# A change to a kernel

A Trainium2 kernel in raw Bass. Each change is traced through the code before it is run; then its result is given, and at the end why.

## The inputs

From the reference program:

~~~python
D_MODEL = 2048
BATCH = 1
SEQ = 512
DEPTH = 1
HEAD_DIM = 64
DIFF_HEADS = D_MODEL // 4 // (2 * HEAD_DIM)
FOX_HEADS = D_MODEL // 4 // HEAD_DIM
NSA_HEADS = D_MODEL // 2 // HEAD_DIM
NSA_GROUPS = 4
NSA_HPG = NSA_HEADS // NSA_GROUPS
CMP_BLOCK = 32
CMP_STRIDE = 16
CMP_HIDDEN = 256
SEL_BLOCK = 64
SEL_TOPK = 16
WINDOW = 512
QBLK = 128
NUM_BUCKETS = 32
MAX_DISTANCE = 128
N_GROUPS = 8
EXPERTS_PER_GROUP = 8
N_EXPERTS = N_GROUPS * EXPERTS_PER_GROUP
TOP_K_EXPERTS = 2
D_EXPERT = D_MODEL // 8
MOE_CHUNK = 128
RMS_EPS = 1e-6
NEG_INF = -1e30
SEL_FORCE = 1e4
D_IN = sum(SPLIT_SIZES)
D_MIX = DIFF_HEADS * 2 * HEAD_DIM + FOX_HEADS * HEAD_DIM + NSA_HEADS * HEAD_DIM
kernel_name = "hybrid_diff_fox_nsa_hmoe"
_drawn_inputs = setup_inputs
def setup_inputs(seed: int = 0) -> dict:
    key = jax.random.key(seed)
    ks = jax.random.split(key, 24)
    def nrm(k, shape, scale):
        return jax.random.normal(k, shape, jnp.float32) * scale
    return {
        "x": nrm(ks[0], (BATCH, SEQ, D_MODEL), 1.0),
        "ln1": 1.0 + nrm(ks[1], (DEPTH, D_MODEL), 0.02),
        "w_in": nrm(ks[2], (DEPTH, D_MODEL, D_IN), D_MODEL ** -0.5),
        "diff_lambda": nrm(ks[3], (DEPTH, 4, HEAD_DIM), 0.1),
        "diff_subln": 1.0 + nrm(ks[4], (DEPTH, 2 * HEAD_DIM), 0.02),
        "fox_bf": 1.0 + 3.0 * jax.random.uniform(ks[5], (DEPTH, FOX_HEADS), jnp.float32),
        "cmp_pos_k": nrm(ks[6], (DEPTH, CMP_BLOCK, HEAD_DIM), 0.1),
        "cmp_w1_k": nrm(ks[7], (DEPTH, CMP_BLOCK * HEAD_DIM, CMP_HIDDEN), (CMP_BLOCK * HEAD_DIM) ** -0.5),
        "cmp_w2_k": nrm(ks[8], (DEPTH, CMP_HIDDEN, HEAD_DIM), CMP_HIDDEN ** -0.5),
        "cmp_pos_v": nrm(ks[9], (DEPTH, CMP_BLOCK, HEAD_DIM), 0.1),
        "cmp_w1_v": nrm(ks[10], (DEPTH, CMP_BLOCK * HEAD_DIM, CMP_HIDDEN), (CMP_BLOCK * HEAD_DIM) ** -0.5),
        "cmp_w2_v": nrm(ks[11], (DEPTH, CMP_HIDDEN, HEAD_DIM), CMP_HIDDEN ** -0.5),
        "t5_table": nrm(ks[12], (NUM_BUCKETS, DIFF_HEADS + NSA_HEADS), 0.5),
        "w_out": nrm(ks[13], (DEPTH, D_MIX, D_MODEL), D_MIX ** -0.5),
        "ln2": 1.0 + nrm(ks[14], (DEPTH, D_MODEL), 0.02),
        "router_group_w": nrm(ks[15], (DEPTH, D_MODEL, N_GROUPS), D_MODEL ** -0.5),
        "router_group_b": nrm(ks[16], (DEPTH, N_GROUPS), 0.01),
        "router_expert_w": nrm(ks[17], (DEPTH, D_MODEL, N_EXPERTS), D_MODEL ** -0.5),
        "router_expert_b": nrm(ks[18], (DEPTH, N_EXPERTS), 0.01),
        "w_gate": nrm(ks[19], (DEPTH, N_EXPERTS, D_MODEL, D_EXPERT), D_MODEL ** -0.5),
        "w_up": nrm(ks[20], (DEPTH, N_EXPERTS, D_MODEL, D_EXPERT), D_MODEL ** -0.5),
        "w_down": nrm(ks[21], (DEPTH, N_EXPERTS, D_EXPERT, D_MODEL), D_EXPERT ** -0.5),
        "ln_f": 1.0 + nrm(ks[22], (D_MODEL,), 0.02),
    }
def setup_inputs(seed=0):
    import zlib
    import numpy as np
    out = dict(_drawn_inputs(seed))
    spreads = {}
    factors = {'diff_lambda': 8.0,
     'diff_subln': 13.616,
     'cmp_pos_k': 42.181,
     'router_group_b': 16.552,
     'router_expert_b': 27.818,
     'ln_f': 7.974,
     'cmp_w1_k': 2.998,
     'cmp_w2_k': 2.75,
     'cmp_pos_v': 4.65,
     'ln2': 5.193}
    for name, (base, spread) in spreads.items():
        noise = np.random.default_rng([zlib.crc32(name.encode()), seed]).standard_normal(out[name].shape)
        drawn = base * np.exp(spread * noise) if base else spread * noise
        out[name] = __import__('jax').numpy.asarray(drawn.astype(out[name].dtype))
    for name, factor in factors.items():
        out[name] = (out[name] * factor).astype(out[name].dtype)
    return out
~~~

## The kernel

This version passes the check below. Parts that the changes do not touch are left out, as marked.

~~~python
import math
from contextlib import ExitStack
import numpy as np
import concourse.bass as bass
from concourse import mybir
F32 = mybir.dt.float32
F32R = mybir.dt.float32r
BF16 = mybir.dt.bfloat16
I32 = mybir.dt.int32
U32 = mybir.dt.uint32
ALU = mybir.AluOpType
ACT = mybir.ActivationFunctionType
# ... lines 13 to 15 left out
T = 512
NT = T // P
KT = D // P
# ... lines 19 to 36 left out
D_EXPERT = D // 8
# ... lines 38 to 47 left out
CAP = 64
# ... lines 49 to 57 left out
C_RANK = C_IOTA + CAP
# ... lines 59 to 71 left out
ALL = [(g, kind, HEADS[g][1], pr, qb) for g in range(len(HEADS)) for kind, pr, qb in STEPS[HEADS[g][0]]]
START = [[step[0] for step in ALL].index(g) for g in range(len(HEADS))] + [len(ALL)]
FOX0, NSA0 = START[UNITS], START[2 * UNITS]
LOOK = 3
# ... lines 76 to 112 left out
def fillings():
    out = [([], []) for _ in range(len(ALL))]
    for g in range(len(HEADS) - 1):
        lo, hi = max(START[g] - LOOK, 0), START[g + 1] - LOOK
        slots = [(n, half) for n in range(lo, hi) for half in range(2 if len(STEPS[HEADS[g][0]]) == NT else 1)]
# ... lines 118 to 128 left out
        places, at = len(slots) - turns, 0
        for j, i in enumerate(tiles):
            parts = (j + 1) * places // len(tiles) - j * places // len(tiles)
            assert parts > 0
            for a in range(parts):
                n, half = slots[at]
                out[n][half].append((i, a * KT // parts, (a + 1) * KT // parts, False))
                at += 1
            if COLUMNS[i][1] == "v":
                n, half = slots[at]
                out[n][half].append((i, KT, KT, True))
                at += 1
        assert at == len(slots)
# ... lines 142 to 149 left out
def split_parts():
    places = [(n, half) for n in range(len(ALL)) for half in range(2)]
    begins, ends = {}, {}
    for z, (n, half) in enumerate(places):
        for tile, lo, hi, turns in FILL[n][half]:
            if lo == 0:
                begins[tile] = z
            if lo < hi == KT or turns:
                ends[tile] = z
    out = {place: [] for place in places}
    for i in range(SPLIT_V, ALL_TILES):
        window = [z for z in range(ends[i - 2] + (2 if COLUMNS[i - 2][1] == "k" else 1), begins[i]) if places[z][0] < NSA0 or places[z][1] == 1]
        window = window[:-1] if len(window) > 3 else window
        for part in range(4):
            out[places[window[part * len(window) // 4]]].append((i, part))
    return out
SPLIT_V = FIRST[9] + 1
SPLITS = split_parts()
OUT_V = ALL_TILES + NT + 1
for a in range(NT + 1):
    for part in range(4):
        step = OUT_FIRST - LOOK * 2 + part if a == 0 else OUT_FIRST + NT * (a - 1) + min(part, 2)
        SPLITS[step, 1].append((ALL_TILES + a, part))
PASSES = T // CAP
PER = PER_GROUP
SLOTS = 6
CHUNKS = 3 * E_ALL
ONCE = (SLOTS,)
# ... lines 178 to 184 stand in the diff
    return max((i for i in range(j) if turn[i] == turn[j]), default=None)
assert 2 * CAP == P and CHUNKS % SLOTS == 0 and PER % 2 == 0
LOAD_ORDER = [(0, 0), (0, 1)] + [load for e in range(1, E_ALL - 2) for load in ((e, 0), (e, 1), (e - 1, 2))]
LOAD_ORDER += [(E_ALL - 3, 2)] + [(e, kind) for e in range(E_ALL - 2, E_ALL) for kind in range(3)]
LOAD_PLACE = {load: n for n, load in enumerate(LOAD_ORDER)}
QUARTERED = ((9, 10), (11, 12))
def slot_of(n):
    return None if n in ONCE else n if n < SLOTS else (n - len(ONCE)) % FAST_SLOTS
def loads_before(n):
    return sum(signals_of(i) for i in range(n) if slot_of(i) == slot_of(n))
def signals_of(n):
    return 4 if any(n in pair for pair in QUARTERED) else 1
def user_before(n):
    return LOAD_ORDER[max(i for i in range(n) if slot_of(i) == slot_of(n))]
assert [user_before(n) for pair in QUARTERED for n in pair] == [(e, kind) for e in range(2) for kind in range(2)]
PIECES = (CHUNKS - 6, CHUNKS - 5, CHUNKS - 3, CHUNKS - 2)
SLOT_LOADS = [sum(signals_of(i) for i in range(CHUNKS - 1) if slot_of(i) == s and i not in PIECES) for s in range(FAST_SLOTS)]
assert [LOAD_ORDER[n] for n in PIECES] == [(e, kind) for e in range(E_ALL - 2, E_ALL) for kind in range(2)]
OUT_OF_RANGE = 4096
def constants():
# ... lines 205 to 228 left out
    c[:, C_IOTA:C_RANK] = np.arange(CAP)
    c[:, C_RANK:C_TOK] = rank
    c[:, C_TOK:C_ROWS] = t.T
    c[:, C_ROWS:] = np.where(rank < CAP, rank, -5000.0)
# ... lines 233 to 263 left out
def hybrid_block_moe_kernel(nc, x_in, ln1, w_in, diff_lambda, diff_subln, fox_bf, cmp_pos_k, cmp_w1_k,
# ... lines 265 to 267 left out
    with ExitStack() as ctx:
# ... lines 269 to 277 left out
        KB = 256
        X0, HT0, MIX0, RING0, AT0, END = 0, 32 * KB, 64 * KB, 96 * KB, 128 * KB, 188 * KB
        arena, rounded = {}, {}
        for name, a, b in (("x", X0, HT0), ("ht", HT0, MIX0), ("mix", MIX0, RING0), ("ring", RING0, AT0), ("at", AT0, END)):
# ... lines 282 to 284 left out
        def region(at, *shape, memory=arena):
            n = int(np.prod(shape))
            (a, whole), = [(a, t) for (a, b), t in memory.items() if a <= at and at + n <= b]
            flat = whole[:, at - a:at - a + n]
# ... lines 289 to 312 left out
        q_live = [[region(AT0 + at * KB, T) for at in (10, 16)], [region(AT0 + at * KB, T) for at in (20, 24)]]
        k_live = [[region(AT0 + at * KB, T) for at in (12, 18)], [region(AT0 + at * KB, T) for at in (22, 26)]]
        v_live = [region(AT0 + at * KB, NT, P) for at in (14, 28, 30)]
# ... lines 316 to 322 left out
        xT = region(HT0, 2, KT, HALF)
# ... lines 324 to 327 left out
        pick = region(RING0 + 28 * KB, PER * CAP)
# ... lines 329 to 348 left out
        at = [0]
        def tiny(*shape):
            n = int(np.prod(shape))
            a = small[:, at[0]:at[0] + n]
            at[0] += n
# ... lines 354 to 381 left out
        ln2_sb = tiny(KT)
# ... lines 383 to 406 left out
        row_hot = region(AT0, NT, P)
        slot_hot = region(AT0 + 2 * KB, 2, NT, CAP)
        y_low = region(AT0, 2, T, memory=rounded)
        spread = [region(AT0 + 4 * KB + KB // 2 + k * P, P, memory=rounded) for k in range(2)]
        logits = region(AT0 + 4 * KB + KB // 2, NT, N_GROUPS + E_ALL)
        tops = region(AT0 + 5 * KB + 3 * KB // 4, 2, NT, E_ALL)
        top1, top2 = tops[:, 0], tops[:, 1]
        marks = region(AT0 + 7 * KB + 3 * KB // 4, 2, NT, 2 * E_ALL)
        e_log = region(RING0 + 24 * KB, NT, E_ALL)
        cand = region(RING0 + 25 * KB, NT, E_ALL)
        cand2 = region(RING0 + 25 * KB, 2, NT, E_ALL)
        slots1 = region(RING0 + 27 * KB, NT, E_ALL)
        strip_sb = region(AT0 + 4 * KB, STRIP)
        negc_sb = region(AT0 + 6 * KB, T)
        banks = psum("banks", [P, 8, T])
        S = banks[:, 0:4, :].rearrange("p (a b) t -> p a b t", a=2)
        PT = banks[:, 4:6, :]
        O = banks[:, 6, :].rearrange("p (a b c) -> p a b c", a=2, b=2)
# ... lines 425 to 431 stand in the diff
        def ends_all(c, g, e8):
            return isinstance(c, int) and isinstance(g, int) and (g, e8) == (N_GROUPS - 1, PER - 1)
        def in_pieces(c, g, e8):
            return isinstance(c, int) and isinstance(g, int) and g == N_GROUPS - 1 and e8 >= PER - 2
        def fast(c):
            return isinstance(c, int)
        def picks_ahead(c, g):
            return g * 2 * KT + (FIRST_MORE * KT if g else 0) if fast(c) else (c * N_GROUPS + g) * KT + N_GROUPS * KT + FIRST_MORE * KT
        def copies_ahead(c, g):
            return g * KT + (FIRST_MORE * KT // 2 if g else 0) if fast(c) else ((c * N_GROUPS + g) * (KT // 2) + N_GROUPS * KT // 2
                                                                               + FIRST_MORE * KT // 2)
        def half_after(g, h):
            return h * (KT // 2) + (FIRST_MORE * KT // 2 if h and not g else 0)
        def begins_all(c, g):
            return isinstance(c, int) and isinstance(g, int) and g == 0
        unit0 = {FIRST[0] + 1: S[:, 0, 0, :], FIRST[0] + 2: S[:, 1, 0, :]}
        lam_tmp = sb("lam_tmp", [P, 2, HD])
        g_tmp = sb("g_tmp", [P, 6, NT, N_GROUPS])
# ... lines 450 to 501 left out
        rstd_copied, own_slots, pick_ready, picked = (sem("rstd_copied"), sem("own_slots"),
                                                           sem("pick_ready"), sem("picked"))
        xT_a, xT_v = sem("xT_a"), sem("xT_v")
# ... lines 505 to 539 left out
        def _(sp):
            smalls = [
# ... lines 542 to 552 left out
                (ln2_sb, ln2[0].rearrange("(p k) -> p k", k=KT)),
            ]
            assert len(smalls) == N_SMALLS
            def load(n):
                if n >= RING:
                    sp.wait_ge(projected, n - RING + 1)
                at = 0
                for col, width in COLUMNS[n][2]:
                    sp.dma_start(ring[n % RING][:, :, at:at + width], w_cols[:, :, col:col + width])\
                      .then_inc(landed[n % RING], 16)
                    at += width
# ... lines 564 to 610 left out
            def load_quarters(pair):
                for k in range(4):
                    part = slice(k * KT // 4 * D_EXPERT, (k + 1) * KT // 4 * D_EXPERT)
                    for n in pair:
# ... lines 615 to 621 left out
                        sp.dma_start(chunk[s][:, part], sources[kind][:, e, part]).then_inc(ex_in[s], 16)
# ... lines 623 to 672 left out
            def load_pieces(pair):
                for k in range(4):
                    part = slice(k * KT // 4 * D_EXPERT, (k + 1) * KT // 4 * D_EXPERT)
                    for n in pair:
# ... lines 677 to 679 left out
                        sp.dma_start(chunk[slot_of(n)][:, part], sources[kind][:, e, part]).then_inc(piece_in[e - E_ALL + 2][k], 16)
# ... lines 681 to 702 left out
            with sp.If(most > CAP):
# ... lines 704 to 713 left out
        def _(pool):
# ... lines 715 to 725 left out
            def gather(c, g, i, b):
# ... lines 727 to 729 left out
                if begins_all(c, g):
# ... lines 731 to 734 left out
                if begins_all(c, g):
# ... lines 736 to 762 left out
            with pool.If(most > CAP):
# ... lines 764 to 768 left out
        def _(pe):
            mm = nc.tensor.matmul
# ... lines 771 to 783 left out
            def project_half(tokens, lo, hi):
                for k in range(lo, hi):
                    for i, (w, h) in enumerate(((w_high[0], hT_high), (w_low[0], hT_high), (w_high[0], hT_low))):
                        ins = mm(PJ[0:MISC, tokens], w[:, k, 0:MISC], h[:, k, tokens],
# ... lines 788 to 800 left out
            def project(n, out, lo, hi, width=P):
                if lo == 0 and n < SPLIT_V:
                    pe.wait_ge(w_split, n + 1)
                elif lo == 0:
                    pe.wait_ge(w_split_v, n - SPLIT_V + 1)
                high, low = w_high[n % 2], w_low[n % RING]
                for k in range(lo, hi):
                    for i, (w, h) in enumerate(((high, hT_high), (low, hT_high), (high, hT_low))):
                        ins = mm(out, w[:, k, 0:width], h[:, k, :], start=k == 0 and i == 0, stop=k == KT - 1 and i == 2)
                if hi == KT:
                    ins.then_inc(projected, 1)
            def project_unit(n, lo, hi):
                if lo == 0:
# ... lines 814 to 816 left out
                project(n, PJ[:], lo, hi)
# ... lines 818 to 827 left out
            mm(Oflat[0:T5_HEADS, 0:STRIP], tab_sb[:], consts[0:BUCKETS + 1, C_BUCKET:C_BUCKET + STRIP],
# ... lines 829 to 840 left out
            for t in range(NT):
                for i in range(t + 1):
                    ins = mm(PT[:, 0, t * FOX_HEADS:(t + 1) * FOX_HEADS], tri[:, 3 * P:4 * P] if i == t else ones,
# ... lines 844 to 848 left out
            for a in range(4):
                kv, half = a // 2, a % 2
                for k in range(KT):
                    ins = mm(H[:, a, :], w1[kv][:, k, half * P:(half + 1) * P],
# ... lines 853 to 861 left out
            for half in range(2):
                ins = mm(Oflat[:, 0:GROUPS * N_CMP], w2k_sb[:, half, :, :].rearrange("p a d -> p (a d)"),
                         gl_h[:, 0, half, :], start=half == 0, stop=half == 1)
            for g in range(GROUPS):
                for half in range(2):
                    ins = mm(Oflat[0:N_CMP, P + g * HD:P + (g + 1) * HD], gl_h[:, 1, half, g * N_CMP:(g + 1) * N_CMP],
# ... lines 868 to 871 left out
            def scores(n):
# ... lines 873 to 879 left out
                for half in range(2):
                    rows = slice(half * HD, (half + 1) * HD)
                    cols = slice(qb * P, (qb + 1) * P)
                    if kind == "cmp":
                        for p2 in range(2):
                            ins = mm(S[:, par, half, p2 * CMP_PAD:(p2 + 1) * CMP_PAD], q[p2][rows, cols],
                                     kcT[rows, u, :], start=True, stop=True)
                    elif kind != "both":
                        W = (qb + 1) * P
                        ins = mm(S[:, par, half, 0:W], q[pr][rows, cols], keys[kind == "win"][rows, 0:W],
                                 start=True, stop=True)
                if kind == "both":
                    W = (qb + 1) * P
                    for win in range(2):
                        for half in range(2):
                            rows = slice(half * HD, (half + 1) * HD)
                            ins = mm(S[:, par, half, win * W:(win + 1) * W], q[pr][rows, cols], keys[win][rows, 0:W],
# ... lines 897 to 912 left out
            def values(n):
# ... lines 914 to 923 left out
                if kind == "diff":
                    for kb in range(qb + 1):
                        ins = mm(O[:, par, 0, :], pT[:, 0, kb * P:(kb + 1) * P], v[:, kb, :],
                                 start=kb == 0, stop=kb == qb)
                else:
                    if kind in ("slc", "both"):
                        mm(O[:, pr, 0, :], vblk[:, u, pr * P:(pr + 1) * P], cmp_pT, start=True, stop=False)
                    blocks = [(part, kb) for part in (("slc", "win") if kind == "both" else (kind,)) for kb in range(qb + 1)]
                    for j, (part, kb) in enumerate(blocks):
                        for half in range(2):
                            rows = slice(half * HD, (half + 1) * HD)
                            cols = {"fox": rows, "slc": slice(0, HD), "win": slice(HD, P)}[part]
                            o = O[rows, par if kind == "fox" else pr, 0, :]
                            ins = mm(o, v[:, kb, cols], pT[:, half, j * P:(j + 1) * P],
                                     start=kind == "fox" and kb == 0, stop=part != "slc" and kb == qb)
                ins.then_inc(outs_ready, 1)
            def fill(n, half):
                for tile, lo, hi, turns in filling(n, half):
                    if lo < hi:
                        project_unit(tile, lo, hi)
# ... lines 944 to 948 left out
            def out_products(out, n, t, first, last):
                c, (w_hi, w_lo) = OUT_LIST[n - ALL_TILES][1], piece(n)
                for i in range(4):
                    for k, (a, b) in enumerate(((mixT_high_r, w_hi), (mixT_high_r, w_lo), (mixT_low_r, w_hi))):
                        ins = mm(out, a[:, 4 * c + i, t * P:(t + 1) * P], b[:, i, :],
# ... lines 954 to 974 left out
            for n in range(ALL_STEPS):
# ... lines 976 to 978 left out
                filled = any(lo < hi for _, lo, hi, _ in filling(n, 0))
# ... lines 980 to 1030 left out
            def add_logits(t):
                pe.wait_ge(x2_copied, 4 * t + 4)
                for k in range(KT):
                    ins = mm(PJ[:, t * R:(t + 1) * R], hT[:, k, t * P:(t + 1) * P], rw_sb[:, k, :],
# ... lines 1035 to 1042 left out
            def place_rows(c):
                pe.wait_ge(row_hot_ready, c + 1)
                fence(c)
                for t in range(NT):
                    ins = mm(acc[:, 2, 0:2 * N_GROUPS], row_hot[:, t, :], placed[:, t, :], start=t == 0, stop=t == NT - 1)
                ins.then_inc(rows_ready2, 1)
            def place_slots(c):
                pe.wait_ge(slots1_ready, c + 1)
                fence(c)
                for t in range(NT):
                    ins = mm(acc[:, 0, 0:E_ALL], row_hot[:, t, :], slots1[:, t, :], start=t == 0, stop=t == NT - 1)
                ins.then_inc(slots_ready, 1)
            def place_marks(c):
                pe.wait_ge(marks_ready, c + 1)
                fence(c)
                for j in range(2 * NT):
                    for side in range(2):
                        ins = mm(acc[side * CAP:(side + 1) * CAP, 1, 0:2 * E_ALL], slot_hot[:, j // NT, j % NT, :],
                                 marks[:, j // NT, j % NT, :], start=j == 0, stop=j == 2 * NT - 1)
                ins.then_inc(spread_ready, 1)
            def keep_busy(n):
                for k in range(n):
                    mm(Oflat[:, 0:P], hT[:, k % (KT // 2), 0:P], ident, start=True, stop=True)
            keep_busy(8)
            pe.wait_ge(group_ready, 1)
            for t in range(NT):
                for i in range(t + 1):
                    ins = mm(acc[:, 3, t * N_GROUPS:(t + 1) * N_GROUPS], before_b[:] if i == t else ones_b[:],
                             group_hot[:, i, :], start=i == 0, stop=i == t)
            for i in range(NT):
                ins = mm(acc[:, 3, NT * N_GROUPS:(NT + 1) * N_GROUPS], ones_b[:], group_hot[:, i, :],
# ... lines 1074 to 1076 left out
            place_rows(0)
            keep_busy(11)
            pe.wait_ge(chosen_ready, 1)
            for t in range(NT):
                for i in range(t + 1):
                    ins = mm(PT[:, 1, t * E_ALL:(t + 1) * E_ALL], before_b[:] if i == t else ones_b[:],
                             chosen[:, i, :], start=i == 0, stop=i == t)
            for i in range(NT):
                ins = mm(PT[:, 0, 0:E_ALL], ones_b[:], chosen[:, i, :], start=i == 0, stop=i == NT - 1)
            ins.then_inc(ranks_ready, 1)
            keep_busy(4)
            place_slots(0)
            keep_busy(6)
            first_rows = xg[0].rearrange("r (p k) -> r k p", k=KT)
            def pick_first(part, j):
                lo, hi = FIRST_PARTS[part]
                if j == 0:
                    pe.wait_ge(first_picks, part + 1)
# ... lines 1095 to 1104 stand in the diff
                if not h:
                    pe.wait_ge(xg_in[g % 2], g // 2 * 16 + 16)
                for j in range(KT):
                    if j == TURN4.index(0):
                        pe.wait_ge(hid_done, g * PER + PER // 2 * h)
                    if j == TURN4.index(2):
                        pe.wait_ge(y_v, 2 * (g * PER + PER // 2 * h - 1) - 1)
                    if j == TURN4.index(3):
                        pe.wait_ge(y_v, 2 * (g * PER + PER // 2 * h - 1))
                    i = last_user(TURN4, j)
                    if i is not None:
                        pe.wait_ge(xT_v if i % 2 else xT_a, copies_ahead(0, g) + half_after(g, h) + i // 2 + 1)
                    slots = pick[:, h * HALF:(h + 1) * HALF]
                    mm(whole_banks[TURN4[j]][:, 0:HALF], rows[:, j, :], slots, start=True, stop=True).then_inc(picked, 1)
            def pick_rows(c, g, i, b, first):
                done = c * N_GROUPS + g
                place = first_banks if first else whole_banks
                pe.wait_ge(pick_ready, done + 1)
# ... lines 1123 to 1126 left out
                for j in range(KT):
# ... lines 1128 to 1131 left out
                    at = last_user(TURN4, j)
                    if at is not None:
                        pe.wait_ge(xT_v if at % 2 else xT_a, copies_ahead(c, g) + (at // 2 + 1))
                    fence(c, g)
                    mm(place[TURN4[j]], rows[:, j, :], pick, start=True, stop=True).then_inc(picked, 1)
            def chunk_landed(c, g, e8, kind):
                slot = (3 * e8 + kind) % SLOTS
                before = (c - 1) * (CHUNKS // SLOTS) + g * (3 * PER // SLOTS) + (SLOT_LOADS[slot] + (3 * e8 + kind) // SLOTS)
                if isinstance(c, int):
                    n = LOAD_PLACE[g * PER + e8, kind]
                    if n in ONCE:
                        pe.wait_ge(once_in, 32)
                        return [part[:, k * D_EXPERT:(k + 1) * D_EXPERT] for part in second_gate for k in range(KT // 2)]
# ... lines 1145 to 1150 left out
            def spread_result(c, g, e8):
# ... lines 1152 to 1155 left out
                for m in range(2):
                    pe.wait_ge(y_v, e * 2 + (m + 1))
                    fence(c, g)
                    for part in (y_high, y_low):
                        for side in range(2):
                            rows = slice(side * CAP, (side + 1) * CAP)
                            ins = mm(acc[:, 2 * m + side, :], spread[e8 % 2][rows, :], part[rows, m, :],
                                     start=e8 == 0 and part is y_high, stop=e8 == PER - 1 and part is y_low)
# ... lines 1164 to 1166 left out
            def gate_up(c, g, e8):
# ... lines 1168 to 1174 left out
                if begins_all(c, g) and any(e8 * CAP == lo for lo, _ in FIRST_PARTS[1:]):
                    picks, done = -1, KT // 2
                if e8 == 0 and not fast(c):
                    pe.wait_ge(xT_a, done + 8)
                    pe.wait_ge(xT_v, done + 8)
                if picks is not None and (g or e8 >= PER // 2):
                    i = max(j for j in range(KT) if TURN4[j] == 1)
                    pe.wait_ge(xT_v if i % 2 else xT_a, done + i // 2 + 1)
                fence(c, g)
                def root_of_slots():
                    for i in range(PER):
                        ins = mm(place[0:CAP, RSTD + i * N_GROUPS:RSTD + (i + 1) * N_GROUPS], pick[:, i * CAP:(i + 1) * CAP],
                                 row_rstd, start=True, stop=True)
                    return ins
                if e8 == 0 and not begins_all(c, g):
                    root_of_slots()
                for j in range(KT):
                    if picks is not None:
# ... lines 1193 to 1200 stand in the diff
                    if begins_all(c, g) and e8 < len(QUARTERED) and j % 4 == 3 and j < KT - 1:
                        ins.then_inc(quarter_used, 1)
                if e8 == 0 and begins_all(c, g):
                    pe.wait_ge(pick_ready, 1)
                    ins = root_of_slots()
                ins.then_inc(gu_done, 1)
            def turn_hidden(c, g, e8):
                pe.wait_ge(hid_done, c * E_ALL + g * PER + e8 + 1)
                fence(c, g)
                for j in range(2):
                    ins = nc.tensor.transpose(gu_bank[e8 % 2][:, D_EXPERT + j * CAP:D_EXPERT + (j + 1) * CAP],
                                              hid[0:CAP, j:D_EXPERT:2], ident[0:CAP, 0:CAP])
                ins.then_inc(hid_transposed, 1)
            def down_product(c, g, e8):
                e = c * E_ALL + g * PER + e8
                down = chunk_landed(c, g, e8, 2)
                pe.wait_ge(hidT_done, e + 1)
                pe.wait_ge(y_v, e * 2)
                fence(c, g)
                for m in range(2):
                    if ends_all(c, g, e8):
                        pe.wait_ge(tail_in[m], 16)
                    for j in range(2):
                        for side in range(2):
                            ins = mm(PT[side * CAP:(side + 1) * CAP, m, :], hidT[:, j, :],
# ... lines 1226 to 1238 left out
            def group(c, g, i, b, begins, final):
                for e8 in range(PER):
                    if in_pieces(c, g, e8):
                        finish_expert(c, g, e8 - 1, begins)
                        gate_up(c, g, e8)
                        continue
                    gate_up(c, g, e8)
                    if begins_all(c, g) and e8 == 0:
                        for part in range(1, len(FIRST_PARTS)):
                            for j in range(KT):
                                pick_first(part, j)
                        place_marks(c)
                    if e8:
                        finish_expert(c, g, e8 - 1, begins)
                    elif not begins:
                        finish_expert(c, g - 1, PER - 1, False)
                    if e8 == PER // 2 - 1 and fast(c):
                        pick_half(g, 1)
                if final:
                    finish_expert(c, g, PER - 1, begins)
                    spread_result(c, g, PER - 1)
                elif fast(c):
# ... lines 1261 to 1267 stand in the diff
            pe.wait_ge(most_ready, 1)
            most = pe.value_load(most_i[0:1, 0:1], min_val=0, max_val=T)
            with pe.If(most > CAP):
                with pe.Fori(1, PASSES + 1) as c:
                    place_rows(c)
                    place_slots(c)
                    place_marks(c)
                    pick_rows(c, 0, 0, 0, True)
                    group(c, 0, 0, 0, True, False)
                    group(c, 1, 0, 1, False, False)
                    with pe.Fori(1, N_GROUPS // 2 - 1) as i:
                        for b in range(2):
                            group(c, i * 2 + b, i, b, False, False)
                    group(c, N_GROUPS - 2, N_GROUPS // 2 - 1, 0, False, False)
                    group(c, N_GROUPS - 1, N_GROUPS // 2 - 1, 1, False, True)
            with pe.Else():
                pe.wait_ge(most_ready, 1)
        @block.scalar
        def _(act):
# ... lines 1287 to 1291 left out
            def round_tile(n):
# ... lines 1293 to 1296 left out
                fn(w_high[n % 2][:, :, 0:width], ring[n % RING][:, :, 0:width], ACT.Copy).then_inc(w_rounded, 1)
# ... lines 1298 to 1300 left out
            def round_rows(t):
                for j in range(4):
                    g = 4 * t + j
                    act.wait_ge(hT_transposed, g + 1)
                    fn(hT_high[:, 4 * j:4 * j + 4, t * P:(t + 1) * P],
                       S[:, g // 2 % 2, g % 2, :].rearrange("p (a b) -> p a b", a=4), ACT.Copy).then_inc(hT_rounded, 1)
# ... lines 1307 to 1323 left out
            def take_out(n):
                g, name, _ = COLUMNS[n]
                if name == "misc":
                    act.wait_ge(projected, n + 1)
                    fn(turning[0:MISC, :], PJ[0:MISC, :], ACT.Copy).then_inc(staged_a, 1)
# ... lines 1329 to 1333 left out
                if name == "v":
                    fn(turning, PJ[:], ACT.Copy).then_inc(staged_a, 1)
# ... lines 1336 to 1338 left out
                if name == "k":
                    for half in range(2):
                        ins = fn(k_live[g % 2][0][half * HD:(half + 1) * HD, :], PJ[0:HD, :], ACT.Copy)
                else:
                    ins = fn(q_live[g % 2][name == "q1"], unit0.get(n, PJ[:]), ACT.Copy, scale=SIGN[kind] * SCALE)
                ins.then_inc(staged_a, 1)
            def take_turned(n):
# ... lines 1346 to 1349 left out
                fn(v_live[g % 3].rearrange("p t n -> p (t n)"), PJ[:], ACT.Copy).then_inc(staged_a, 1)
# ... lines 1351 to 1355 left out
            fn(strip_sb[0:T5_HEADS, :], Oflat[0:T5_HEADS, 0:STRIP], ACT.Copy, scale=-1.0).then_inc(strip_copied, 1)
            def copy_kv(j):
                act.wait_ge(projected, 2 + j)
                for e in range(2):
                    ins = fn(kv2[0:HD, 2 * j + e, :], S[e * HD:(e + 1) * HD, j // 2, j % 2, :], ACT.Copy)
# ... lines 1361 to 1364 left out
            fn(fg[:].rearrange("p t n -> p (t n)"), PJ[:, 0:NT * MISC], ACT.Copy).then_inc(staged_a, 1)
            act.wait_ge(staged_a, 2)
            fn(gates, fg[:, :, FOX_HEADS:], ACT.Exp, scale=-1.0).then_inc(g_exp, 1)
# ... lines 1368 to 1371 left out
            fn(fz[:, 1], fz[:, 1], ACT.Exp, scale=-1.0).then_inc(f_exp, 1)
# ... lines 1373 to 1383 left out
            fn(negc_sb[0:FOX_HEADS, :], PT[0:FOX_HEADS, 1, :], ACT.Copy, scale=-1.0).then_inc(cum_copied_a, 1)
            act.wait_ge(gelu_in, 1)
            fn(gl_a, gl_a, ACT.Tanh, scale=math.sqrt(2 / math.pi)).then_inc(gelu_tanh, 1)
            act.wait_ge(projected, K0 + 1)
            round_after(K0)
            def exps(n):
# ... lines 1390 to 1394 left out
                if kind == "cmp":
                    ins = fn(probs[:, par, 0, 0:P].rearrange("p (h n) -> p h n", h=2), S[:, par, :, 0:2 * CMP_PAD],
                             ACT.Exp, scale=-1.0)
                elif kind == "both":
                    W = (qb + 1) * P
                    for half in range(2):
                        for win in range(2):
                            keys = slice(win * W, (win + 1) * W)
                            ins = fn(probs[:, par, half, keys], S[:, par, half, keys], ACT.Exp,
                                     bias=nmx_both[:, par, half, win:win + 1], scale=SIGN[kind],
                                     accum_out=rsum_both[:, par, half, win:win + 1])
                else:
                    for half in range(2):
                        ins = fn(probs[:, par, half, 0:(qb + 1) * P], S[:, par, half, 0:(qb + 1) * P], ACT.Exp,
                                 bias=nmx[:, par, half:half + 1], scale=SIGN[kind], accum_out=rsum[:, par, half:half + 1])
                ins.then_inc(exp_done, 1)
            def copy_pT(n):
# ... lines 1412 to 1416 left out
                fn(cmp_pT if kind == "cmp" else pT[:, 0, 0:w], PT[:, 0, 0:w], ACT.Copy).then_inc(pT_copied_a, 1)
# ... lines 1418 to 1422 left out
            def take_outs(n, half):
                for tile, lo, hi, _ in filling(n, half):
                    if lo < hi == KT:
# ... lines 1426 to 1432 left out
            def turn_next(n):
                return n < ALL_STEPS and any(turns and lo == KT for _, lo, _, turns in filling(n, 0))
            def out_copy(n):
# ... lines 1436 to 1440 left out
                if kind == "diff":
                    ins = fn(diff_rows[:, qb, u * P:(u + 1) * P], O[:, n % 2, 0, :], ACT.Copy)
                elif kind == "fox":
                    ins = fn(mixT[:, UNITS + u, cols], O[:, n % 2, 0, :], ACT.Copy)
                else:
                    ins = fn(mixT[:, 2 * UNITS + 2 * u + pr, cols], O[:, pr, 0, :], ACT.Copy)
                ins.then_inc(out_done, 1)
            def round_mix(c, t):
                act.wait_ge(out_done, OUTS[START[4 * c] if c < 3 else ALL_STEPS])
                cols = slice(t * P, (t + 1) * P)
                fn(mixT_high_r[:, 4 * c:4 * c + 4, cols], mixT[:, 4 * c:4 * c + 4, cols], ACT.Copy).then_inc(mix_high, 1)
# ... lines 1452 to 1481 left out
            for u, bank in enumerate((PT[:, 0, :], PT[:, 1, :], PJ[:], Oflat)):
                act.wait_ge(diff_turned, u + 1)
                fn(mixT_high_r[:, u, :], bank, ACT.Copy).then_inc(diff_high, 1)
# ... lines 1485 to 1487 left out
            def turn_copy(g):
                t, j = divmod(g, 4)
                act.wait_ge(x2_transposed, g + 1)
                fn(hT[:, 4 * j:4 * j + 4, t * P:(t + 1) * P], turn_banks[j].rearrange("p (a b) -> p a b", a=4), ACT.Copy)\
# ... lines 1492 to 1505 left out
            for g in range(4, 4 * NT):
                turn_copy(g)
                if g == 4 + NT:
                    for t in range(NT):
                        root(ss[:, t:t + 1], NT + 2 + t)
            act.wait_ge(g_max, 1)
            fn(g_tmp[:, 1], g_tmp[:, 0], ACT.Exp).then_inc(g_exped, 1)
            def copy_picked(c, g, first):
                place = first_banks if first else whole_banks
                for j in range(0, KT, 2):
                    act.wait_ge(picked, picks_ahead(c, g) + (j + 1))
                    fn(xT[:, :, j, :], place[TURN4[j]].rearrange("p (h s) -> p h s", h=2), ACT.Copy, scale=ln2_sb[:, j:j + 1])\
                        .then_inc(xT_a, 1)
            def copy_half(g, h):
                for j in range(0, KT, 2):
                    act.wait_ge(picked, picks_ahead(0, g) + 2 * half_after(g, h) + j + 1)
                    fn(xT[:, 0, j, :], whole_banks[TURN4[j]][:, 0:HALF], ACT.Copy, scale=ln2_sb[:, j:j + 1]).then_inc(xT_a, 1)
            def copy_first(part):
# ... lines 1524 to 1530 stand in the diff
                    act.wait_ge(acc_added, done * NT + (n + 1))
                    if not fast(c) or done or n:
                        act.wait_ge(acc_squared, done * NT + n)
                    fn(acc[:, q, :], xg[b][:, q * T:(q + 1) * T], ACT.Square, accum_out=ss4[:, q:q + 1]).then_inc(acc_squared, 1)
                act.wait_ge(f_ms, done + 1)
                fn(fms, fms, ACT.Sqrt).then_inc(f_root, 1)
            def gate(c, g, e8):
                e = c * E_ALL + g * PER + e8
                place = gu_bank[e8 % 2]
                act.wait_ge(gu_done, e + 1)
                act.wait_ge(hid_done, e)
                if e8 == 0:
                    fn(rstd_of_slot[0:CAP, :], place[0:CAP, RSTD:RSTD + PER * N_GROUPS], ACT.Copy).then_inc(rstd_copied, 1)
                    act.wait_ge(rstd_copied, c * N_GROUPS + g + 1)
                fn(silu[0:CAP, :], place[0:CAP, 0:D_EXPERT], ACT.Silu,
                   scale=rstd_of_slot[0:CAP, bass.ds(e8 * N_GROUPS + g, 1)]).then_inc(silu_done, 1)
                if ends_all(c, g, e8):
                    fn(warm, ident[:, 0:1], ACT.Sqrt)
            def take_result(c, g, e8):
                e = c * E_ALL + g * PER + e8
                act.wait_ge(spread_built, e + 1)
                for m, done in enumerate((half_down, down_done)):
                    act.wait_ge(done, e + 1)
                    fn(y_high[:, m, :], PT[:, m, :], ACT.Copy, scale=own_weight[e8 % 2]).then_inc(y_a, 1)
# ... lines 1555 to 1578 left out
            for part in range(len(FIRST_PARTS)):
                copy_first(part)
# ... lines 1581 to 1584 left out
            with act.If(most > CAP):
# ... lines 1586 to 1597 left out
        def _(dve):
# ... lines 1599 to 1784 left out
            def split_quarters(n, half):
                for tile, part in SPLITS[n, half]:
                    if part == 0:
                        dve.wait_ge(w_rounded, tile + 1)
                    ks = slice(4 * part, 4 * part + 4)
                    ins = v.tensor_tensor(w_low[tile % RING][:, ks, :], ring[tile % RING][:, ks, :],
                                          w_high[tile % 2][:, ks, :].bitcast(F32), ALU.subtract)
                    if part == 3:
# ... lines 1793 to 1800 left out
            def after_fill(n, half):
                for tile, lo, hi, turns in filling(n, half):
                    if lo < hi == KT:
# ... lines 1804 to 1821 left out
            for n in range(ALL_STEPS):
                ends_k = any(COLUMNS[tile][1] == "k" and lo < hi == KT for tile, lo, hi, _ in filling(n, 0))
# ... lines 1824 to 1863 left out
            for m in range(NT):
                if m == NT - 2:
                    dve.wait_ge(rw_in, 32)
                    v.tensor_tensor(rw_sb, rw_sb, bcast(ln2_sb, 2, N_GROUPS + E_ALL), ALU.mult).then_inc(rw_ready, 1)
# ... lines 1868 to 1926 left out
            def build_pick(c, g):
# ... lines 1928 to 1930 left out
                v.tensor_tensor(pick.rearrange("p (e s) -> p e s", e=PER), bcast(iota, 1, PER), bcast(group_slots, 2, CAP),
# ... lines 1932 to 1938 left out
            pick_by_slots = pick.rearrange("p (e s) -> p e s", e=PER)
            for lo, hi in FIRST_PARTS:
                es = slice(lo // CAP, hi // CAP)
                v.tensor_tensor(pick_by_slots[:, es, :], bcast(iota, 1, es.stop - es.start),
                                bcast(group_slots[:, es], 2, CAP), ALU.is_equal).then_inc(first_picks, 1)
            es = slice(HALF // CAP, PER)
            v.tensor_tensor(pick_by_slots[:, es, :], bcast(iota, 1, PER - es.start), bcast(group_slots[:, es], 2, CAP),
                            ALU.is_equal).then_inc(pick_ready, 1)
            def copy_picked(c, g, first):
                place = first_banks if first else whole_banks
                for j in range(1, KT, 2):
                    dve.wait_ge(picked, picks_ahead(c, g) + (j + 1))
                    v.tensor_scalar(xT[:, :, j, :], place[TURN4[j]].rearrange("p (h s) -> p h s", h=2), ln2_sb[:, j:j + 1], None,
                                    ALU.mult).then_inc(xT_v, 1)
            def copy_half(g, h):
                for j in range(1, KT, 2):
                    dve.wait_ge(picked, picks_ahead(0, g) + 2 * half_after(g, h) + j + 1)
                    v.tensor_scalar(xT[:, 0, j, :], whole_banks[TURN4[j]][:, 0:HALF], ln2_sb[:, j:j + 1], None, ALU.mult)\
                        .then_inc(xT_v, 1)
            def copy_first(part):
# ... lines 1959 to 1965 stand in the diff
            link(v.tensor_reduce(rank_f[:], cand2, AX_X, ALU.add))
            v.tensor_tensor(slot_hot, bcast(bcast(iota, 1, NT), 1, 2), bcast(rank_f[:], 3, CAP), ALU.is_equal)
            dve.wait_ge(g_exped, 1)
            link(v.tensor_reduce(g_sum, g_tmp[:, 1], AX_X, ALU.add))
            dve.wait_ge(e_exped, 1)
            link(v.tensor_scalar(one_e, ex, 1.0, None, ALU.add))
            link(v.tensor_tensor(one_e, one_e, g_sum, ALU.mult))
            link(v.reciprocal(wts[:, 0, :], one_e))
            link(v.tensor_tensor(wts[:, 0, :], wts[:, 0, :], rstd, ALU.mult))
            link(v.tensor_tensor(wts[:, 1, :], wts[:, 0, :], ex, ALU.mult))
            link(v.tensor_scalar(rowv1, grank, 1.0, None, ALU.add))
            v.tensor_tensor(marks[:, :, :, E_ALL:], tops, bcast(wts, 3, E_ALL), ALU.mult)
            v.tensor_tensor(marks[:, :, :, 0:E_ALL], tops, bcast(bcast(rowv1, 2, E_ALL), 1, 2), ALU.mult)\
                .then_inc(marks_ready, 1)
            link(v.tensor_reduce(p_g[:, 0:1], PT[:, 0, 0:E_ALL], AX_X, ALU.max))
            link(v.scalar_tensor_tensor(p_g[:, 0:1], p_g[:, 1:2], -float(P - CAP), p_g[:, 0:1], ALU.add, ALU.max))
            v.tensor_copy(most_i[:], p_g[:, 0:1]).then_inc(most_ready, 1)
            def take_marks(c):
                dve.wait_ge(spread_ready, c + 1)
# ... lines 1985 to 2000 left out
            def build_spread(c, g, e8):
                at = bass.ds(g * PER + e8, 1)
                v.tensor_copy(own_weight[e8 % 2], weight_of_slot[:, at])
                v.tensor_scalar(spread[e8 % 2], row_iota, row_of_slot[:, at], None, ALU.is_equal).then_inc(spread_built, 1)
            def hidden(c, g, e8):
# ... lines 2006 to 2008 left out
                v.tensor_tensor(hid[0:CAP, :], silu[0:CAP, :], gu_bank[e8 % 2][CAP:2 * CAP, 0:D_EXPERT], ALU.mult)\
                    .then_inc(hid_done, 1)
            def copy_hidT(c, g, e8):
                dve.wait_ge(hid_transposed, c * E_ALL + g * PER + e8 + 1)
                v.tensor_copy(hidT, gu_bank[e8 % 2][:, D_EXPERT:D_EXPERT + 2 * CAP].rearrange("p (a b) -> p a b", a=2))\
# ... lines 2014 to 2020 left out
            def last_norm(c, g, b):
# ... lines 2022 to 2024 left out
                if begins_all(c, g):
# ... lines 2026 to 2028 left out
            def group(c, g, i, b, final, begins):
                for e8 in range(PER):
                    before = None if e8 == 0 and begins else (c, g, e8 - 1) if e8 else (c, g - 1, PER - 1)
                    if begins_all(c, g) and e8 == 0:
                        for part in range(1, len(FIRST_PARTS)):
                            copy_first(part)
# ... lines 2035 to 2073 left out
            with dve.If(most > CAP):
                link(v.tensor_scalar(rowv, grank, float(CAP), None, ALU.add))
                with dve.Fori(1, PASSES + 1) as c:
                    link.loop(c - 1, 5)
                    link(v.tensor_scalar(rowv, rowv, -float(CAP), None, ALU.add))
# ... lines 2079 to 2081 left out
                    v.tensor_tensor(slot_hot, bcast(bcast(iota, 1, NT), 1, 2), bcast(bcast(rowv, 2, CAP), 1, 2), ALU.is_equal)
# ... lines 2083 to 2119 left out
~~~

## The check

Each version is built for the chip and then run in the instruction-level simulator with its race detector on. The run must end, and the outputs must be finite and agree with the reference within bounds. A version can fail by a data race, a semaphore race, a deadlock, NaN or inf, wrong values, a read of memory that it has not written, or a refusal by the build. The simulator fills memory that was never written with NaN and refuses most reads of bytes that still belong to an earlier tile.

## Change 1, to the kernel above

~~~diff
--- before.py
+++ after.py
@@ -178,7 +178,7 @@
 FAST_SLOTS = SLOTS + 2
 HALF = PER // 2 * CAP
 BANK_ORDER = (0, 1, 2, 3)
-FIRST_PARTS = ((0, HALF),)
+FIRST_PARTS = ((0, 2 * CAP), (2 * CAP, HALF))
 FIRST_MORE = len(FIRST_PARTS) - 1
 TURN4 = (0, 1, 2, 3) * 3 + (0, 2, 3, 0)
 def last_user(turn, j):
@@ -425,7 +425,7 @@
         PJ = banks[:, 7, :]
         acc = banks[:, 0:4, :]
         first_banks = (banks[:, 6, :], PJ, banks[:, 2, :], banks[:, 3, :])
-        first_places = (banks[:, 6, :], banks[:, 2, :], banks[:, 3, :], banks[:, 0, :])
+        first_places = ((banks[:, 6, :], banks[:, 2, :], banks[:, 3, :], banks[:, 0, :]), (banks[:, 2, :], banks[:, 3, :], banks[:, 0, :]))
         RSTD = D_EXPERT + 2 * CAP
         whole_banks = (banks[:, 6, :], PJ, PT[:, 0, :], PT[:, 1, :])
         gu_bank = (PJ, banks[:, 6, :])
@@ -1095,10 +1095,11 @@
                 if part == 0 and j == 0:
                     pe.wait_ge(idx_ready, 1)
                     pe.wait_ge(xg_in[0], 16)
-                at = part * KT + j - len(first_places)
+                places = first_places[part]
+                at = j - len(places)
                 if at >= 0:
-                    pe.wait_ge(xT_v if at % 2 else xT_a, at // 2 + 1)
-                mm(first_places[j % 4][:, 0:hi - lo], first_rows[:, j, :], pick[:, lo:hi], start=True, stop=True).then_inc(picked, 1)
+                    pe.wait_ge(xT_v if at % 2 else xT_a, part * KT // 2 + at // 2 + 1)
+                mm(places[j % len(places)][:, 0:hi - lo], first_rows[:, j, :], pick[:, lo:hi], start=True, stop=True).then_inc(picked, 1)
             def pick_half(g, h):
                 pe.wait_ge(pick_ready, g + 1)
                 rows = xg[g % 2].rearrange("r (p k) -> r k p", k=KT)
@@ -1193,8 +1194,6 @@
                         pe.wait_ge(xT_v if j % 2 else xT_a, done + j // 2 + 1)
                     if j % 4 == 0 and in_pieces(c, g, e8):
                         pe.wait_ge(piece_in[e8 - PER + 2][j // 4], 32)
-                    if begins_all(c, g) and e8 == 0 and j + len(first_places) < KT:
-                        pick_first(0, j + len(first_places))
                     x = xT[:, 0 if fast(c) else e8 // 4, j, e8 % 4 * CAP:(e8 % 4 + 1) * CAP]
                     mm(place[0:CAP, 0:D_EXPERT], x, gate[j], start=j == 0, stop=j == KT - 1)
                     ins = mm(place[CAP:2 * CAP, 0:D_EXPERT], x, up[j], start=j == 0, stop=j == KT - 1)
@@ -1261,7 +1260,7 @@
                     pick_half(g + 1, 0)
                 else:
                     pick_rows(c, g + 1, i + b, 1 - b, False)
-            for j in range(len(first_places)):
+            for j in range(KT):
                 pick_first(0, j)
             for g in range(N_GROUPS):
                 group(0, g, g // 2, g % 2, g == 0, g == N_GROUPS - 1)
@@ -1524,7 +1523,7 @@
                 lo, hi = FIRST_PARTS[part]
                 for j in range(0, KT, 2):
                     act.wait_ge(picked, part * KT + j + 1)
-                    fn(xT[:, 0, j, lo:hi], first_places[j % 4][:, 0:hi - lo], ACT.Copy, scale=ln2_sb[:, j:j + 1]).then_inc(xT_a, 1)
+                    fn(xT[:, 0, j, lo:hi], first_places[part][j % len(first_places[part])][:, 0:hi - lo], ACT.Copy, scale=ln2_sb[:, j:j + 1]).then_inc(xT_a, 1)
             def square_rows(c, g, b):
                 done = c * N_GROUPS + g
                 for n, q in enumerate(BANK_ORDER):
@@ -1959,7 +1958,7 @@
                 lo, hi = FIRST_PARTS[part]
                 for j in range(1, KT, 2):
                     dve.wait_ge(picked, part * KT + j + 1)
-                    v.tensor_scalar(xT[:, 0, j, lo:hi], first_places[j % 4][:, 0:hi - lo], ln2_sb[:, j:j + 1], None, ALU.mult)\
+                    v.tensor_scalar(xT[:, 0, j, lo:hi], first_places[part][j % len(first_places[part])][:, 0:hi - lo], ln2_sb[:, j:j + 1], None, ALU.mult)\
                         .then_inc(xT_v, 1)
             copy_first(0)
             link(v.tensor_tensor(cand2, tops, bcast(ranks, 1, 2), ALU.mult))
~~~

### Trace

1. Hunks in order.
- `FIRST_PARTS` becomes two parts, (0, 128) and (128, 256), so `FIRST_MORE` goes from 0 to 1. This feeds `picks_ahead`, `copies_ahead`, `half_after`, the `first_picks` loop and the `copy_first` loops.
- `first_places` becomes one tuple per part: banks 6, 2, 3, 0 for part 0 and banks 2, 3, 0 for part 1.
- `pick_first` picks its bank by part and waits on `xT_a`/`xT_v` with a base of `part * KT // 2`.
- `gate_up` loses the interleaved `pick_first(0, j + 4)`.
- Before the groups, PE now issues all 16 picks of part 0.
- ACT and DVE `copy_first` index the new tuples.

2. Part 0 on PE, with KT = 16. For j = 0..3, `at` is negative and the banks are 6, 2, 3, 0, as before. At j = 4, `at` = 0 and the wait is `xT_a` >= 1. At j = 9, `at` = 5 gives `xT_v` >= 3, met by copy 5. At j = 15, `at` = 11 gives `xT_v` >= 6, met by copy 11, the previous user of bank 0. Each wait names the copy that frees the bank.

3. Could hoisting all the picks hang PE? Copy j waits only for `picked` >= j + 1. ACT and DVE both reach `copy_first(0)` without needing `gu_done`: DVE calls it straight after the pick masks, and ACT calls it before its `If`. Pick 4 needs copy 0, and copy 0 needs pick 0. The chain moves forward. The removed block held no waits besides those inside `pick_first`.

4. Masks. PER * CAP = 512. DVE builds es 0:2, then 2:4, each with `first_picks` + 1, then 4:8 with `pick_ready`. Part 0 waits for 1 and reads columns 0:128; part 1 waits for 2 and reads 128:256. `root_of_slots` reads all eight blocks after `pick_ready` >= 1. Every column is written before it is read.

5. Part 1 follows `gate_up(0, 0, 0)`. For j = 0..2 there is no `xT_a`/`xT_v` wait in `pick_first`, and the banks are 2, 3, 0. Are the last part 0 readers finished? They are copies 13 (bank 2), 14 (bank 3) and 15 (bank 0). The gate loop waits `xT_v if j % 2 else xT_a, done + j // 2 + 1`, which reaches 8 on both semaphores if `picks` is set and `done` is 0 at expert 0. The setting lines, 1168 to 1174, are left out, but the passing loop reads the same just-copied `xT` values under that wait.

6. Inside part 1: j = 3 has `at` = 0 and waits `xT_a` >= 9, the ninth ACT copy, which is part 1's copy 0 from bank 2. j = 8 has `at` = 5 and waits `xT_v` >= 11, copy 5, the same bank index 2. j = 15 has `at` = 12 and waits `xT_a` >= 15, copy 12, index 0. The readers use `picked` >= 16 + j + 1 with the same modulus 3, so producer and reader agree on the bank and the count.

7. The last three part 1 copies are j = 13 from bank 3 (DVE), 14 from bank 0 (ACT) and 15 from bank 2 (DVE). Does PE rewrite these banks too soon? `place_marks` writes only bank 1. `gate_up` for expert 1 writes bank 6, and the down products write banks 4 and 5. The first writer of banks 0 to 3 is `spread_result` of expert 0, which waits `y_v` >= 1. The DVE step behind `y_v` follows `copy_first(1)` in DVE's queue and needs the result of ACT's `y_high`, which follows ACT's `copy_first(1)`. The Trainium skill page on PSUM describes the ScalarE and VectorE queues as strict FIFO. The two copies on DVE and the one on ACT therefore precede the increment.

8. Bank 6 for expert 1: its last part 0 user is j = 12, copied at `xT_a` = 7. Expert 0's gate loop already waited for 8. Leaving bank 6 out of part 1 keeps it free for `gu_bank[1]`, and bank 7 holds expert 0's gate and up result, which part 1 does not touch.

9. `xT` use. Part 0 covers columns 0:128, experts 0 and 1. Part 1 writes 128:256 while PE reads 0:128 at most, so the bytes are disjoint. At expert 2, e8 * CAP = 128 equals the second `lo`, so `picks, done = -1, 8`; the loop waits 9 for j = 0 and 16 for j = 14 and 15. Expert 3 follows on the same PE queue with the data already waited for.

10. Counters. `half_after(0, 1)` = 8 + 8 = 16. `copy_half(0, 1)` waits `picked` >= 32 + j + 1, and 32 picks have gone before. `pick_half(0, 1)` at j = 4 waits `xT_a` >= 17, the first copy after 16. `picks_ahead(0, 1)` = 32 + 16 = 48 = three sets of 16; `copies_ahead(0, 1)` = 16 + 8 = 24. The last group starts at 7 * 32 + 16 = 240 picks and ends at 272. The slow pass at c = 1 gives 128 + 128 + 16 = 272 picks and 64 + 64 + 8 = 136 copies per engine. All agree.

11. Overwriting `xT` with half 1: `pick_half(0, 1)` is issued after `gate_up` of expert 3, and its copies wait for its picks. Matmuls complete in program order by the Trainium skill's TensorE page, so the reads are finished.

12. Does part 1 deadlock against marks? PE runs the part 1 picks before `place_marks`, and pick 4 needs a DVE copy (`at` = 1). DVE makes `marks_ready` before its group, then runs `copy_first(1)` as the first work in `group` at expert 0. The call of `take_marks(0)` lies in lines left out. If it stood before `group` it would wait for `spread_ready` and close a cycle; no printed line puts it there, and the existing order on both engines (copies opening the group, marks placed after the picks) fits a later call. This remains the main uncertainty.

13. Expert 0's hidden product comes after `copy_first(1)` on DVE, and ACT's gate comes after both parts. PE needs neither between `gate_up(0, 0, 0)` and part 1, so those edges form no cycle. Operands are 128 columns of fp32 within one bank, and no SBUF is added.

14. The riskiest new access is part 1's picks into banks 2, 3 and 0. Their entry is covered by expert 0's `xT` waits, their reuse by `part * KT // 2 + at // 2 + 1`, and their exit by `y_v`. The counters already carried the `FIRST_MORE` terms, and they balance. The forecast is a pass, with the unseen place of `take_marks(0)` as the remaining risk.

Verdict before the run: it passes the check (chance of passing: 84 in 100).

### Result

The version passed the check. It also gave the right result on a Trainium2 chip.

## Why change 1 passed

A near version failed with a data race:

~~~text
PsumBankConflict: PSUM bank conflict (core 0): PE WRITE(banks) and the earlier Activation READ(banks) both use PSUM bank 6, partitions 0-31, and nothing orders them: the earlier instruction is Activation instruction #590 and engine PE is only synchronized with Activation instructions through #589.
Prior Instruction I-17172 : ACT Activation wait:S[picked]>=29 out=[dt.float32@ht_region_set+3200:[[8192, 128], [1, 128]]] in=[dt.float32@banks_set+3072:[[4096, 128], [1, 128]], 0, dt.float32@small_set+597:[[896, 128], [1, 1]], 0] func=ActivationFunctionType.Copy  update:S[xT_a]++1
[cut]
~~~

From that version to this one (the hunks that bear on the fault; 2 others are left out):

~~~diff
--- before.py
+++ after.py
@@ -426,5 +426,5 @@
         acc = banks[:, 0:4, :]
         first_banks = (banks[:, 6, :], PJ, banks[:, 2, :], banks[:, 3, :])
-        first_places = (banks[:, 6, :], banks[:, 2, :], banks[:, 3, :], banks[:, 0, :])
+        first_places = ((banks[:, 6, :], banks[:, 2, :], banks[:, 3, :], banks[:, 0, :]), (banks[:, 2, :], banks[:, 3, :], banks[:, 0, :]))
         RSTD = D_EXPERT + 2 * CAP
         whole_banks = (banks[:, 6, :], PJ, PT[:, 0, :], PT[:, 1, :])
@@ -1096,8 +1096,9 @@
                     pe.wait_ge(idx_ready, 1)
                     pe.wait_ge(xg_in[0], 16)
-                at = part * KT + j - len(first_places)
+                places = first_places[part]
+                at = j - len(places)
                 if at >= 0:
-                    pe.wait_ge(xT_v if at % 2 else xT_a, at // 2 + 1)
-                mm(first_places[j % 4][:, 0:hi - lo], first_rows[:, j, :], pick[:, lo:hi], start=True, stop=True).then_inc(picked, 1)
+                    pe.wait_ge(xT_v if at % 2 else xT_a, part * KT // 2 + at // 2 + 1)
+                mm(places[j % len(places)][:, 0:hi - lo], first_rows[:, j, :], pick[:, lo:hi], start=True, stop=True).then_inc(picked, 1)
             def pick_half(g, h):
                 pe.wait_ge(pick_ready, g + 1)
@@ -1525,5 +1524,5 @@
                 for j in range(0, KT, 2):
                     act.wait_ge(picked, part * KT + j + 1)
-                    fn(xT[:, 0, j, lo:hi], first_places[j % 4][:, 0:hi - lo], ACT.Copy, scale=ln2_sb[:, j:j + 1]).then_inc(xT_a, 1)
+                    fn(xT[:, 0, j, lo:hi], first_places[part][j % len(first_places[part])][:, 0:hi - lo], ACT.Copy, scale=ln2_sb[:, j:j + 1]).then_inc(xT_a, 1)
             def square_rows(c, g, b):
                 done = c * N_GROUPS + g
@@ -1960,5 +1959,5 @@
                 for j in range(1, KT, 2):
                     dve.wait_ge(picked, part * KT + j + 1)
-                    v.tensor_scalar(xT[:, 0, j, lo:hi], first_places[j % 4][:, 0:hi - lo], ln2_sb[:, j:j + 1], None, ALU.mult)\
+                    v.tensor_scalar(xT[:, 0, j, lo:hi], first_places[part][j % len(first_places[part])][:, 0:hi - lo], ln2_sb[:, j:j + 1], None, ALU.mult)\
                         .then_inc(xT_v, 1)
             copy_first(0)
~~~

The easiest place to break was bank 6, which is both `first_places[0][0]` and `gu_bank[1]`, expert 1's gate and up bank. The new second tuple, `(banks[:, 2, :], banks[:, 3, :], banks[:, 0, :])`, keeps part 1's picks out of it. Its last early reader is therefore part 0's copy 12, ACT's seventh. Part 1's pick 3 already waits `xT_a` >= 8 + 0 + 1 = 9 before PE reaches expert 1.

The near version used four banks for both parts. Its message names an ACT read of bank 6 with `wait:S[picked]>=29`: 16 + 12 + 1, part 1's copy 12. The output offset 3200 = 12 * 256 + 128 agrees. That copy brings `xT_a` to 15. The largest `xT_a` wait of part 1's picks was at j = 14: `at` = 26, value 14. This matches being synchronized through #589 but not #590. The PE write is likely `gate_up` of expert 1, since the message does not name it.

The deciding rule comes from the message and the PSUM page: different engines' accesses to one bank and quadrant must be ordered. Inside part 1, `part * KT // 2 + at // 2 + 1` with `places[j % len(places)]` names the last reader under modulus 3. The near version was not run on a chip.

The trace in hindsight. Step 8 decided it: part 1 leaves bank 6 free for `gu_bank[1]`. The printed wait `xT_a` >= 9 also covers copy 12 of part 0, without the left-out lines on which step 8 leans.

Step 7 is false in "The first writer of banks 0 to 3 is `spread_result`": `place_marks` writes bank 1 first, so the statement holds only for banks 0, 2 and 3. Part 1 does not use bank 1. The counts in steps 2, 6, 9 and 10 recount correctly.

Steps 5, 7, 8 and 12 rest partly on left-out lines: the setting of `picks` and `done`, the DVE step behind `y_v`, and the call of `take_marks(0)`. The pass settles the deadlock doubt of step 12 and shows no unordered entry or exit in the simulator run.

To carry over. When a pipelined copy-out is split into parts that rotate through PSUM banks, list for each bank the last reader of the last part and check that the next writer outside the rotation is ordered behind it. Waits between the rotation's own picks leave its final copies uncovered.
